# Modulated block: two-direction gated mixing, pooling branch and squared-ReLU feed-forward network

A Trainium2 kernel in Tile, and a series of changes to it. Each change is traced through the code, then its result is given.

The kernel normalises 2,048 tokens of width 1,024, projects them, scans four heads forwards and backwards, adds a pooled branch, and ends in a squared-ReLU feed-forward part that forms seven block products per quad. Most large matmuls run on split high and low F32R parts, accumulate in PSUM, and are evacuated by the scalar and vector engines. Intermediates pass between the phases through DRAM tiles such as `qk_d`, `o_d`, `mod_d`, `h2_d` and `a_d`. Pools hand out slots by tag, and the pools of the mixing half have all ended with `mix.close()`, before those of the feed-forward half open. The waits between engines and DMAs are derived from the recorded reads and writes of each tile.

## The inputs

The reference program's inputs, by name, type and shape:

~~~text
x: float32 [1, 2048, 1024]
c: float32 [1, 1024]
w_ada: float32 [1, 1024, 6144]
b_ada: float32 [1, 6144]
g_mix: float32 [1, 1024]
w_in: float32 [1, 1024, 2576]
b_igate: float32 [1, 2, 4]
b_fgate: float32 [1, 2, 4]
g_head: float32 [1, 512]
w_pool: float32 [1, 4, 128, 128]
pool_scale: float32 [1, 512]
w_out: float32 [1, 1024, 1024]
g_ffn: float32 [1, 1024]
w_ff1: float32 [1, 1024, 4096]
w_ff2: float32 [1, 4096, 1024]
g_final: float32 [1024]
~~~

## The kernel

This version passes the check below. Parts that the changes do not touch are left out, as marked.

~~~python
from contextlib import ExitStack
import concourse.bass as bass
import concourse.tile as tile
from concourse import mybir
from concourse.masks import make_identity
from concourse._compat import with_exitstack
F32 = mybir.dt.float32
F32R = mybir.dt.float32r
BF16 = mybir.dt.bfloat16
AF = mybir.ActivationFunctionType
ALU = mybir.AluOpType
PSUM = bass.MemoryType.PSUM
DRAM = bass.MemoryType.DRAM
P = 128
D = 1024
T = 2048
KT = D // P
NT = T // P
NB = T // 512
H = 4
DFF = 4096
NF = DFF // P
EPS = 1e-6
WIN = (2, 4, 8, 16)
NEG = -1.0e30
EVERY = 2
MODS = (range(16, 20), range(20, 28), range(28, 38), range(38, 48))
VG = 272
@with_exitstack
def block_kernel(ctx, tc, x, x_t, cb, w_ada, b_ada, g_mix, g_ffn, g_head, p_scale, w_col, w_vg,
                 w_v2, w_o, w_1, w_2, w_pool, b_gate, edge, g_fin, out):
    nc = tc.nc
    ve, sc, gp, pe, dma = nc.vector, nc.scalar, nc.gpsimd, nc.tensor, nc.sync.dma_start
    def asf(ap):
        return ap.bitcast(F32)
    dram = ctx.enter_context(tc.tile_pool(name="dram", bufs=1, space=DRAM))
    const = ctx.enter_context(tc.tile_pool(name="const", bufs=1))
    big = ctx.enter_context(tc.tile_pool(name="big", bufs=7))
    mix = ExitStack()
    big8 = mix.enter_context(tc.tile_pool(name="big8", bufs=1))
    wq = mix.enter_context(tc.tile_pool(name="wq", bufs=2))
    wev = mix.enter_context(tc.tile_pool(name="wev", bufs=3))
    wp = mix.enter_context(tc.tile_pool(name="wp", bufs=2))
    psA = mix.enter_context(tc.tile_pool(name="psA", bufs=2, space=PSUM))
    def raw(name, n=D):
        t = wp.tile([P, D], F32, tag="raw", name=name, bufs=3)
        return t[:, :n]
    def evt(name):
        return wev.tile([P, 528], F32, tag="ev", name=name)
    def mm(name):
        return psA.tile([P, 512], F32, tag="mm", name=name)
    def tp(name):
        return psA.tile([P, 512], F32, tag="tp", name=name)
    ident = const.tile([P, P], F32, name="ident")
    make_identity(nc, ident)
    ones = const.tile([P, P], F32, name="ones")
    gp.memset(ones, 1.0)
    mhalf = const.tile([P, 4], F32, name="mhalf")
    gp.memset(mhalf, -0.5)
    def small(name, src, n):
        t = const.tile([P, n], F32, name=name)
        dma(t, src)
        return t
    c_bc = wp.tile([P, D], F32, tag="bc", name="c_bc", bufs=1)
# ... lines 65 to 68 left out
    mod = const.tile([P, 48], F32, name="mod")
    s1 = const.tile([P, KT], F32, name="s1")
    s2 = const.tile([P, KT], F32, name="s2")
    G2 = const.tile([P, 2, P], F32, name="G2")
    rstd2 = const.tile([P, NT], F32, name="rstd2")
    def late_consts():
        return (small("gffn", g_ffn, KT), small("ghead", g_head, H), small("pscale", p_scale, 4),
                small("bgate", b_gate, 2))
    dma_act = nc.scalar.dma_start
    qk_d = [[dram.tile([P, 2, 512], F32, name=f"qkd{h}_{b}") for b in range(NB)] for h in range(H)]
    kw_d = [[dram.tile([P, 4, P], F32, name=f"kwd{h}_{b}") for b in range(NB)] for h in range(H)]
    v_d = [dram.tile([H, P, 4, 129], F32, name=f"vd{b}") for b in range(NB)]
    o_d = [dram.tile([P, H, 512], F32, name=f"od{b}") for b in range(NB)]
    hm_d = [dram.tile([P, H, 512], F32, name=f"hmd{b}") for b in range(NB)]
    yb_d = [dram.tile([P, 4, 512], F32, name=f"ybd{b}") for b in range(NB)]
    ua_d = dram.tile([H * NT, 2, 2, P], F32, name="uad")
    mod_d = dram.tile([48, P], F32, name="modd")
    wo_d = [dram.tile([P, D], F32, name=f"wod{g}") for g in range(4)]
    xa_d = [[dram.tile([P, 2, D], F32, name=f"xad{c}_{q}") for q in range(8)] for c in range(4)]
    h2_d = [dram.tile([P, KT, 512], F32, name=f"h2d{b}") for b in range(NB)]
    th_d = [dram.tile([4, P, 4, 512], F32, name=f"thd{s}") for s in range(2)]
    tw_d = [dram.tile([7, P, 4, 512], F32, name=f"twd{c}") for c in range(4)]
    a_d = [[dram.tile([4, P, 7, 4, P], F32, name=f"ad{c}_{s}") for s in range(2)] for c in range(4)]
    def mod_col(j, w=None):
        if w is None:
            w = raw(f"ada{j}")
        dma(w, w_ada[j])
        ve.scalar_tensor_tensor(w, w, 1.0, c_bc, ALU.mult, ALU.mult, accum_out=mod[:, j:j + 1])
        ve.tensor_tensor(mod[:, j:j + 1], mod[:, j:j + 1], bada[:, j:j + 1], ALU.add)
    def rstd_of(dst, ss, n):
        m = dst.shape[1]
        gp.tensor_scalar(dst, ss, 1.0 / n, EPS, ALU.mult, ALU.add)
        gp.tensor_tensor(dst, dst, mhalf[:, :m], ALU.pow)
    Hh, Hl = [None] * NB, [None] * NB
    with tc.tile_pool(name="pv", bufs=1) as pv, tc.tile_pool(name="psV", bufs=2, space=PSUM) as psV:
        sgc = pv.tile([P, D], F32, tag="xt", name="sgc", bufs=4)
        for n in range(2):
            q = slice(512 * n, 512 * n + 512)
            ps = tp(f"c{n}")
            pe.matmul(ps, ones[0:1, :], c_row[:, q], start=True, stop=True)
            sc.activation(sgc[:, q], ps, AF.Sigmoid)
            ve.tensor_tensor(c_bc[:, q], ps, sgc[:, q], ALU.mult)
        def stats(i, t):
            ss = rstd2[:, i:i + 1]
            junk = evt(f"jk{i}").bitcast(BF16)
            sc.activation(junk[:, :D], t, AF.Square, accum_out=ss)
            rstd_of(ss, ss, D)
            return ss
        def h_tiles(b):
            Hh[b] = big.tile([P, KT, 512], F32R, tag="big", name=f"Hh{b}")
            Hl[b] = (big8 if b == NB - 1 else big).tile([P, KT, 512], F32R, tag="big", name=f"Hl{b}")
        def first_block():
            ts = []
            for i in range(4):
                t = pv.tile([P, D], F32, tag="xt", name=f"xt{i}", bufs=4)
                dma(t, x[i * P:(i + 1) * P, :])
                ts.append(t)
            for i in range(4):
                ve.tensor_scalar(ts[i], ts[i], stats(i, ts[i]), None, ALU.mult)
            h_tiles(0)
            return ts
        def later_block(b):
            dg = evt(f"dg{b}")[:, :512].rearrange("p (j n) -> p j n", j=4)
            for j in range(4):
                i = 4 * b + j
                t = raw(f"xs{i}")
                dma(t, x[i * P:(i + 1) * P, :])
                ve.tensor_scalar(dg[:, j], ident, stats(i, t), None, ALU.mult)
            h_tiles(b)
            xk = []
            for q in range(4):
                t = pv.tile([P, 2, 512], F32, tag="xt", name=f"xk{b}_{q}", bufs=4)
# ... lines 141 to 143 left out
        def rms_rows(b, dg):
            ps = tp(f"rb{b}")
            for j in range(4):
                pe.matmul(ps[:, j * P:(j + 1) * P], ones, dg[:, j], start=True, stop=True)
            return ps
        def split_k(b, k, src):
            hf = pv.tile([P, 512], F32, tag="hf", name=f"hf{b}_{k}", bufs=2)
            sc.activation(hf, src, AF.Identity, bias=mod[:, k:k + 1], scale=s1[:, k:k + 1])
            sc.copy(Hh[b][:, k, :], hf)
            ve.tensor_tensor(Hl[b][:, k, :], hf, asf(Hh[b][:, k, :]), ALU.subtract)
        def norm_first(ts, k):
            ps = tp(f"xT{k}")
            for j in range(4):
                pe.transpose(ps[:, j * P:(j + 1) * P], ts[j][:, k * P:(k + 1) * P], ident)
            split_k(0, k, ps)
        def norm_later(b, rb, xk, k):
            ve.tensor_tensor(xk[k], xk[k], rb, ALU.mult)
            split_k(b, k, xk[k])
        vgh, vgl, v2h, v2l = [], [], [], []
        def vg_weights():
            for p2 in range(KT // 2):
                r = raw(f"vg{p2}", 2 * VG).rearrange("p (a n) -> p a n", a=2)
                dma(r, w_vg[:, 2 * p2:2 * p2 + 2, :])
                hh = pv.tile([P, 2, VG], F32R, name=f"vgh{p2}")
                hl = pv.tile([P, 2, VG], F32R, name=f"vgl{p2}")
# ... lines 169 to 172 left out
            for p4 in range(KT // 4):
                r = raw(f"v2{p4}").rearrange("p (a n) -> p a n", a=4)
                dma(r, w_v2[:, 4 * p4:4 * p4 + 4, :])
                hh = wq.tile([P, 4, 256], F32R, tag="whi", name=f"v2h{p4}")
                hl = wq.tile([P, 4, 256], F32R, tag="wlo", name=f"v2l{p4}")
# ... lines 178 to 182 left out
        def vg_mm(i, k):
# ... lines 184 to 186 left out
            elif k == 0 and i == 3:
                vacc[i] = (tp(f"vgp{i}"), psV.tile([P, 512], F32, tag="v2", name=f"v2p{i}"))
            elif k == 0:
                vacc[i] = (psV.tile([P, 512], F32, tag="vg", name=f"vgp{i}"),
                           psV.tile([P, 512], F32, tag="v2", name=f"v2p{i}"))
# ... lines 192 to 200 left out
        def vg_out(i):
            b, j = divmod(i, 4)
            pa, pb = vacc.pop(i)
            g = G2.rearrange("p w (d h c) -> p d w h c", d=2, h=H)[:, :, :, :, i]
            ve.tensor_copy(g, pa[:, 0:16].rearrange("p (d w h) -> p d w h", d=2, w=2))
            vt = evt(f"vt{i}")[:, :516].rearrange("p (h e) -> p h e", h=H)
            sc.copy(vt[:, 0:2, 0:P], pa[:, 16:VG].rearrange("p (h e) -> p h e", h=2))
            ve.tensor_copy(vt[:, 2:4, 0:P], pb[:, 0:256].rearrange("p (h e) -> p h e", h=2))
            gp.memset(vt[:, :, P:P + 1], 1.0)
            dma(v_d[b][:, :, j, :].rearrange("h p e -> p h e"), vt)
        for k in range(KT):
            if k % 2 == 0:
                ada = big.tile([P, 4, D], F32, tag="big", name=f"ada_{k}")
# ... lines 214 to 235 left out
    gc = gstack.enter_context(tc.tile_pool(name="gc", bufs=1))
    vcol = gc.tile([P, P], F32, name="vcol")
    wkcol = gc.tile([P, P], F32, name="wkcol")
    emcol = gc.tile([P, P], F32, name="emcol")
    decb = gc.tile([P, P], F32, name="decb")
    def gate_rows(pg):
        def gt(name, n=P):
            return pg.tile([P, n], F32, name=name)
# ... lines 244 to 267 left out
        rows = pg.tile([1, 4, P], F32, name="g_rows")
# ... lines 269 to 318 left out
    def col_weights(ci):
        r = raw(f"wr{ci}").rearrange("p (k n) -> p k n", k=KT)
        dma(r, w_col[ci])
        hh = wq.tile([P, KT, P], F32R, tag="whi", name=f"wh{ci}")
        hl = wq.tile([P, KT, P], F32R, tag="wlo", name=f"wl{ci}")
        sc.copy(hh, r)
        ve.tensor_tensor(hl, r, asf(hh), ALU.subtract)
        return hh, hl
    def col_mm(ci, b, w):
        hh, hl = w
        ps = mm(f"c{ci}_{b}")
        for k in range(KT):
            pe.matmul(ps, hh[:, k], Hh[b][:, k], start=k == 0, stop=False)
            pe.matmul(ps, hh[:, k], Hl[b][:, k], start=False, stop=False)
            pe.matmul(ps, hl[:, k], Hh[b][:, k], start=False, stop=k == KT - 1)
            if k in (2, 5, 7):
                yield
        return ps
    def mod_row(j0):
        return mod_d[j0:j0 + KT, :].rearrange("(o a) n -> o (a n)", o=1).broadcast_to([P, D])
    with tc.tile_pool(name="pu", bufs=2) as pu, tc.tile_pool(name="psU", bufs=2, space=PSUM) as psU:
        wpl = pu.tile([P, 4, P], F32, name="wpl", bufs=1)
        dma(wpl, w_pool)
        edgec = pu.tile([P, 64], F32, name="edgec", bufs=1)
        dma(edgec, edge)
        pgs = ExitStack()
        pg = pgs.enter_context(tc.tile_pool(name="pg", bufs=1))
        gates = gate_rows(pg)
        w = col_weights(15)
        for g in (3, 2, 1, 0):
            win = WIN[g]
            hw = win // 2
            u = pu.tile([P, T + 16], F32, tag="u", name=f"u{g}")
            gp.memset(u[:, 0:8], 0.0)
            gp.memset(u[:, T + 8:T + 16], 0.0)
            for b in range(NB):
                cg = col_mm(12 + g, b, w)
                while True:
                    try:
                        next(cg)
                    except StopIteration as e:
                        ps = e.value
                        break
                if b or g < 3:
                    next(gates, None)
                sc.copy(u[:, 8 + 512 * b:8 + 512 * b + 512], ps)
                if b == 1:
                    wn = col_weights(11 + g if g else 4)
            w = wn
            s = pu.tile([P, T + 16], F32, tag="s", name=f"s{g}", bufs=1)
# ... lines 369 to 384 left out
            for n in range(2):
                ps = psU.tile([P, 512], F32, tag="y", name=f"wof{g}_{n}")
                pe.matmul(ps, wpl[:, g], wr[:, 512 * n:512 * n + 512], start=True, stop=True)
                e = evt(f"woe{g}_{n}")[:, :512]
                sc.copy(e, ps)
                dma(wo_d[g][:, 512 * n:512 * n + 512], e)
            for j in MODS[g]:
                mod_col(j)
        pgs.close()
        for k in range(KT):
            ve.scalar_tensor_tensor(s2[:, k:k + 1], mod[:, 32 + k:33 + k], 1.0, gffn[:, k:k + 1],
                                    ALU.add, ALU.mult)
    with tc.tile_pool(name="ps_", bufs=2) as sp, tc.tile_pool(name="psS", bufs=1, space=PSUM) as psS:
        def qk_proj(h, C):
            def k_post(b, ps):
                vt = sp.tile([P, 4, 129], F32, tag="va", name=f"va{h}_{b}", bufs=2)
                dma(vt, v_d[b][h])
                e = evt(f"k{h}_{b}")[:, :512]
                sc.copy(e, ps)
                dma(qk_d[h][b][:, 1, :], e)
                yield
                pt = tp(f"kn{h}_{b}")
                for j in range(4):
                    pe.transpose(pt[:, j * P:(j + 1) * P], e[:, j * P:(j + 1) * P], ident)
                pt = pt.rearrange("p (c e) -> p c e", c=4)
                r0 = h * NT + 4 * b
                kf = evt(f"kf{h}_{b}")[:, :512].rearrange("p (c e) -> p c e", c=4)
                kb = sp.tile([P, 4, P], F32, tag="kb", name=f"kb{h}_{b}", bufs=1)
                r1 = r0 + 64
                ve.tensor_tensor(kb, pt, wkcol[:, r1:r1 + 4].unsqueeze(2).broadcast_to([P, 4, P]), ALU.mult)
                ve.tensor_tensor(kf, pt, wkcol[:, r0:r0 + 4].unsqueeze(2).broadcast_to([P, 4, P]), ALU.mult)
                dma(kw_d[h][b], kf)
                yield
                for j0 in (3, 1):
                    kv = psS.tile([P, 2, 256], F32, tag="kv", name=f"kvb{h}_{4 * b + j0}")
                    for j in (j0, j0 - 1):
                        c = 4 * b + j
                        if c == 0:
                            break
                        kvj = kv[:, j0 - j, 0:129]
                        pe.matmul(kvj, kb[:, j], vt[:, j], start=True, stop=True)
                        Cn = sp.tile([P, 129], F32, tag="Cb", name=f"Cb{h}_{c}", bufs=17)
                        if c == NT - 1:
                            ve.tensor_copy(Cn, kvj)
                        else:
                            ve.scalar_tensor_tensor(Cn, C[c], decb[:, r1 + j:r1 + j + 1], kvj,
                                                    ALU.mult, ALU.add)
                        C[c - 1] = Cn
                    yield
            def q_post(b, ps):
                e = evt(f"q{h}_{b}")[:, :512]
                sc.mul(e, ps, float(P) ** -0.5)
                dma(qk_d[h][b][:, 0, :], e)
            p = iter(())
            if h == 0:
                wk_, wq_ = wn, col_weights(0)
            else:
                wq_, wk_ = col_weights(h), col_weights(4 + h)
            for n in range(2 * NB):
                is_k = (n < NB) == (h == 0)
                b = NB - 1 - n % NB if is_k else n % NB
                g = col_mm(4 + h if is_k else h, b, wk_ if is_k else wq_)
                while True:
                    try:
                        next(g)
                    except StopIteration as e:
                        ps = e.value
                        break
# ... lines 453 to 456 left out
                if is_k:
                    p = k_post(b, ps)
                    next(p)
                else:
                    q_post(b, ps)
            for _ in p:
                yield
        def scan(h, Cb):
            X = {}
            def s0(c):
                b, j = divmod(c, 4)
                if c % 2 == 0:
                    sl = slice(j * P, (j + 2) * P)
                    q2 = sp.tile([P, 2, 2 * P], F32, tag="q2", name=f"q2{h}_{c}")
                    dma(q2, qk_d[h][b][:, :, sl])
                    w2 = sp.tile([P, 2, P], F32, tag="w2", name=f"w2{h}_{c}")
                    dma(w2, kw_d[h][b][:, j:j + 2, :])
                    v2 = sp.tile([P, 2, 129], F32, tag="v2", name=f"v2{h}_{c}")
# ... lines 475 to 478 left out
                ua = sp.tile([P, 2, 2, P], F32, tag="ua", name=f"ua{h}_{c}", bufs=4)
# ... lines 480 to 483 left out
            def s1(c):
                x_ = X[c]
                W, A = x_["W"], x_["A"]
# ... lines 487 to 493 left out
                S = psS.tile([P, 512], F32, tag="S", name=f"S{h}_{c}")
# ... lines 495 to 497 left out
            def s2(c):
# ... lines 499 to 502 left out
                num = psS.tile([P, 2, 256], F32, tag="num", name=f"n{h}_{c}", bufs=2)
# ... lines 504 to 508 left out
                if c < NT - 1:
                    pe.matmul(num[:, 1, 0:129], A[:, 1], Cb[c], start=False, stop=True)
                    kv = psS.tile([P, 2, 256], F32, tag="kv", name=f"kvf{h}_{c}")[:, 0, 0:129]
                    pe.matmul(kv, x_["w"], v, start=True, stop=True)
                    Cn = sp.tile([P, 129], F32, tag="Cf", name=f"Cf{h}_{c}")
                    if c == 0:
                        ve.tensor_copy(Cn, kv)
                    else:
                        ve.scalar_tensor_tensor(Cn, Cf, decb[:, r0:r0 + 1], kv, ALU.mult, ALU.add)
                    X["C"] = Cn
                den = sp.tile([P, 2], F32, tag="den", name=f"den{h}_{c}")
# ... lines 520 to 524 left out
                if a == 0:
                    X["hm"] = sp.tile([P, 2, P], F32, tag="hm", name=f"hm{h}_{c}", bufs=2)
                    X["ss"] = sp.tile([P, 2], F32, tag="ss", name=f"hss{h}_{c}")
# ... lines 528 to 530 left out
                jk = sp.tile([P, P], BF16, tag="jk", name=f"jk{h}_{c}", bufs=1)
# ... lines 532 to 536 left out
            def s3(c):
                b, j = divmod(c, 4)
                hm = X[c]["hm"]
                pt = tp(f"hT{h}_{c}")
                pe.transpose(pt[:, 0:P], hm[:, 0], ident)
                pe.transpose(pt[:, P:2 * P], hm[:, 1], ident)
                if j == 1:
                    X["e"] = sp.tile([P, 512], F32, tag="hme", name=f"hme{h}_{b}", bufs=1)
                e = X["e"]
                sc.mul(e[:, (j - 1) * P:(j + 1) * P], pt[:, 0:2 * P], ghead[:, h:h + 1])
                if j == 3:
                    dma(hm_d[b][:, h, :], e)
# ... lines 549 to 564 left out
        def o_proj(h):
            w = col_weights(8 + h)
            for b in range(NB):
                ps = yield from col_mm(8 + h, b, w)
                e = evt(f"o{h}_{b}")[:, :512]
                sc.copy(e, ps)
                dma_act(o_d[b][:, h, :], e)
        def chain(*gs):
            for g in gs:
                yield from g
        Cb = [None] * NT
        for _ in qk_proj(0, Cb):
            pass
        mt = tp("modT")
        pe.transpose(mt[0:48, 0:P], mod, ident)
        me = evt("modTe")
        sc.copy(me[0:48, 0:P], mt[0:48, 0:P])
        dma(mod_d, me[0:48, 0:P])
        for h in range(H):
            Cn = [None] * NT
            if h + 1 < H:
                fill = qk_proj(h + 1, Cn)
            else:
                fill = chain(*(o_proj(i) for i in range(H)))
            n = 0
# ... lines 590 to 595 left out
            Cb = Cn
    gstack.close()
    mix.close()
    BANK = "xywzxwz"
    NP = len(BANK)
    with (tc.tile_pool(name="pe2", bufs=8) as pe2, tc.tile_pool(name="pal", bufs=8) as pal,
          tc.tile_pool(name="px4", bufs=2) as px4,
          tc.tile_pool(name="pr4", bufs=4) as pr4, tc.tile_pool(name="pf", bufs=1) as pf,
          tc.tile_pool(name="psF", bufs=2, space=PSUM) as psF):
        def e2(name):
            return pe2.tile([P, 512], F32, tag="e2", name=name)
        def r4(name):
            return pr4.tile([P, D], F32, tag="r4", name=name)
        def x4(name):
            return px4.tile([P, D], F32, tag="x4", name=name)
        def row(name, src):
            t = pf.tile([P, D], F32, tag="row", name=name)
            dma(t, src)
            return t
        def j4(name):
            return pf.tile([P, 512], F32, tag="s2", name=name, bufs=8)
        def bank(c, name):
            return psF.tile([P, 512], F32, tag=c, name=name)
        def split(src, name):
            hl = pal.tile([P, 4, P], F32R, tag="al", name=f"{name}l")
            hh = pf.tile([P, 4, P], F32R, tag="ah", name=f"{name}h", bufs=8)
            s3 = src.rearrange("p (k n) -> p k n", k=4)
            sc.copy(hh, s3)
            ve.tensor_tensor(hl, s3, asf(hh), ALU.subtract)
            return hh, hl
        def b_operand(src, name):
            t = big.tile([P, 2, 4, 512], F32R, tag="big", name=name)
            for k in range(0, 4, 2):
                r = r4(f"r{name}_{k}").rearrange("p (k n) -> p k n", k=2)
                dma(r, src[:, k:k + 2])
                sc.copy(t[:, 0, k:k + 2], r)
                ve.tensor_tensor(t[:, 1, k:k + 2], r, asf(t[:, 0, k:k + 2]), ALU.subtract)
            return t
        def b_sums(load, stores):
            rows = [r4(f"j{n}") for n in range(2)]
            b11, b12, b21, b22 = t = [r[:, 512 * n:512 * n + 512] for r in rows for n in range(2)]
            load(t)
            for _ in range(4):
                yield
            T = {}
# ... lines 641 to 646 left out
        def h_sums(s, k):
            lo, hi = h2_d[2 * s], h2_d[2 * s + 1]
            def load(t):
                for n, src in enumerate((lo[:, k], hi[:, k], lo[:, 4 + k], hi[:, 4 + k])):
                    dma(t[n], src)
            return b_sums(load, [th_d[s][n, :, k] for n in range(4)])
        def w_sums(c, k):
            lo, hi = w_2[8 * c + k], w_2[8 * c + 4 + k]
            def load(t):
                for n, src in enumerate((lo[:, 0:512], lo[:, 512:], hi[:, 0:512], hi[:, 512:])):
                    dma(t[n], src)
                    gp.tensor_tensor(t[n], t[n], gt2[:, 512 * (n % 2):512 * (n % 2) + 512], ALU.mult)
                for n, place in ((0, 0), (2, 4), (3, 6)):
                    dma(tw_d[c][place, :, k], t[n])
            return b_sums(load, [tw_d[c][n, :, k] for n in (3, 1, 2, 5)])
        def h_src(s):
            lo, hi, t = h2_d[2 * s], h2_d[2 * s + 1], th_d[s]
            return [lo[:, 0:4], t[1], t[2], t[0], lo[:, 4:8], t[3], hi[:, 4:8]]
        def w_src(c):
            return [tw_d[c][n] for n in range(NP)]
        woh, wol = {}, {}
        def out_weights():
            gt1 = row("gt1", mod_row(16))
            for q in (1, 0):
                hh = big.tile([P, 4, D], F32R, tag="big", name=f"woh{q}")
                hl = big.tile([P, 4, D], F32R, tag="big", name=f"wol{q}")
                for r in range(4):
                    w = r4(f"wo{q}_{r}")
                    dma(w, w_o[r] if q == 0 else wo_d[r])
                    ve.tensor_tensor(w, w, gt1, ALU.mult)
                    sc.copy(hh[:, r], w)
                    ve.tensor_tensor(hl[:, r], w, asf(hh[:, r]), ALU.subtract)
                    woh[4 * q + r], wol[4 * q + r] = hh[:, r], hl[:, r]
        Y, XO, XR = {}, {}, {}
        def y_prep(i):
            b, j = divmod(i, 4)
            def load(name, src):
                t = j4(f"{name}{i}")
                dma(t.rearrange("p (k n) -> p k n", k=4), src[b][:, :, j * P:(j + 1) * P])
                return t
            ob, hb, yb = load("ob", o_d), load("hb", hm_d), load("yb", yb_d)
            sc.activation(ob, ob, AF.Sigmoid)
            ve.tensor_tensor(hb, hb, ob, ALU.mult)
            Y[i] = split(hb, f"ya{i}"), split(yb, f"yb{i}")
        def out_mm(i):
            (ah, al), (bh, bl) = Y.pop(i)
            acc = [bank("wz"[n], f"op{i}_{n}") for n in range(2)]
            for q in range(KT):
                k = (q + 4) % KT
                yh, yl = (bh[:, k - 4], bl[:, k - 4]) if q < 4 else (ah[:, k], al[:, k])
                for m, (y, w) in enumerate(((yh, woh), (yh, wol), (yl, woh))):
                    for n in range(2):
                        pe.matmul(acc[n], y, w[k][:, n * 512:n * 512 + 512], start=q == 0 and m == 0,
                                  stop=q == KT - 1 and m == 2)
            return acc
        def x_rows(i):
            XO[i] = x4(f"xo{i}")
            dma(XO[i], x[i * P:(i + 1) * P, :])
        def out_post(i, acc):
            xt = XO.pop(i)
            for n in range(2):
                s_ = slice(n * 512, n * 512 + 512)
                ve.tensor_tensor(xt[:, s_], acc[n], xt[:, s_], ALU.add)
            dma(xa_d[0][4 * (i // 8) + i % 4][:, i // 4 % 2], xt)
            junk = e2(f"xj{i}").bitcast(BF16)
            sc.activation(junk, xt, AF.Square, accum_out=rstd2[:, i:i + 1])
            rstd_of(rstd2[:, i:i + 1], rstd2[:, i:i + 1], D)
            xr = r4(f"xr{i}")
            ve.tensor_scalar(xr, xt, rstd2[:, i:i + 1], None, ALU.mult)
            XR[i] = xr
        def tile_T(i):
            b, j = divmod(i, 4)
            src = XR.pop(i)
            for q in range(2):
                pt = bank("xy"[q], f"h2T{i}_{q}")
                for r in range(4):
                    k = 4 * q + r
                    pe.transpose(pt[:, r * P:(r + 1) * P], src[:, k * P:(k + 1) * P], ident)
                hf = e2(f"h2f{i}_{q}")
                for r in range(4):
                    k = 4 * q + r
                    sc.activation(hf[:, r * P:(r + 1) * P], pt[:, r * P:(r + 1) * P], AF.Identity,
                                  bias=mod[:, 24 + k:25 + k], scale=s2[:, k:k + 1])
                dma(h2_d[b][:, 4 * q:4 * q + 4, j * P:(j + 1) * P], hf.rearrange("p (r n) -> p r n", r=4))
        def product(ps, A, B, start):
            (ah, al), (bh, bl) = A, (B[:, 0], B[:, 1])
            for k in range(4):
                for n, (a, b) in enumerate(((ah, bh), (ah, bl), (al, bh))):
                    pe.matmul(ps, a[:, k], b[:, k], start=start and k == 0 and n == 0,
                              stop=k == 3 and n == 2, skip_group_check=not start)
        class First:
            def __init__(self, s, c, i):
                self.s, self.c, self.i = s, c, i
                self.name = f"f{s}{c}{i}"
            def load(self):
                self.rows = []
                for r in range(2):
                    t = (x4, r4)[r](f"{self.name}w{r}")
                    dma(t, w_1[8 * self.c + 4 * r + self.i])
                    self.rows.append(t)
            def prep(self):
                n, A = self.name, []
                self.A = A
                lo, hi = self.rows
                a11, a12, a21, a22 = lo[:, :512], lo[:, 512:], hi[:, :512], hi[:, 512:]
                def s_(k):
                    return pf.tile([P, 512], F32, tag="s2", name=f"{n}s{k}", bufs=8)
                A.append(split(a11, f"{n}0"))
                yield
                s1, s2_ = s_(1), s_(2)
                ve.tensor_tensor(s1, a21, a22, ALU.add)
                ve.tensor_tensor(s2_, s1, a11, ALU.subtract)
                A.append(split(s2_, f"{n}1"))
                yield
                s3 = s_(3)
                ve.tensor_tensor(s3, a11, a21, ALU.subtract)
                A.append(split(s3, f"{n}2"))
                yield
                A.append(split(s1, f"{n}3"))
                yield
                A.append(split(a12, f"{n}4"))
                yield
                A.append(split(a22, f"{n}5"))
                yield
                ve.tensor_tensor(s2_, a12, s2_, ALU.subtract)
                A.append(split(s2_, f"{n}6"))
                yield
            def post(self, p, ps):
                n = self.name
                def relu2(dst, src):
                    sc.activation(dst, src, AF.Relu)
                    sc.activation(dst, dst, AF.Square)
                def store(o, t):
                    dma(a_d[self.c][self.s][:, :, o, self.i, :].rearrange("j p t -> p j t"),
                        t.rearrange("p (j t) -> p j t", j=4))
                if p == 0:
                    self.m1 = e2(f"{n}m")
                    sc.copy(self.m1, ps)
                elif p == 1:
                    self.u2 = e2(f"{n}u")
# ... lines 787 to 799 left out
                elif p == 5:
# ... lines 801 to 803 left out
                    store(4, self.c21)
                else:
                    c12 = self.u2
                    ve.tensor_tensor(c12, ps, self.u2, ALU.add)
                    relu2(c12, c12)
                    def sums():
                        t1, t3 = e2(f"{n}t1"), e2(f"{n}t3")
                        ve.tensor_tensor(t1, c12, self.c22, ALU.add)
                        store(3, t1)
                        ve.tensor_tensor(t3, self.c11, c12, ALU.subtract)
                        store(2, t3)
                        t2 = c12
                        ve.tensor_tensor(t2, t1, self.c11, ALU.subtract)
                        store(1, t2)
                        t4 = e2(f"{n}t4")
                        ve.tensor_tensor(t4, self.c21, t2, ALU.subtract)
                        store(6, t4)
                    return sums
        class Second:
            def __init__(self, c, s, j):
                self.c, self.s, self.j = c, s, j
                self.q = 4 * s + j
                self.name = f"g{c}{s}{j}"
            def load(self):
                self.rows = []
                for p in range(3):
                    self.load_a(p)
            def load_a(self, p):
                r = j4(f"{self.name}r{p}")
                dma(r, a_d[self.c][self.s][self.j, :, p].rearrange("p i t -> p (i t)"))
                self.rows.append(r)
            def prep(self):
                n, A = self.name, []
                self.A = A
                self.acc = [f(f"{n}acc{h}") for h, f in enumerate((x4, r4))]
                for p in range(NP):
                    if p + 3 < NP:
                        self.load_a(p + 3)
                    A.append(split(self.rows[p], f"{n}{p}"))
                    if p == 2:
                        for h in range(2):
                            dma(self.acc[h], xa_d[self.c][self.q][:, h])
                    yield
            def post(self, p, ps):
                n, acc = self.name, self.acc
                c11, c12, c21, c22 = (acc[h][:, 512 * g:512 * g + 512] for h in range(2) for g in range(2))
                def add(dst, src):
                    ve.tensor_tensor(dst, src, dst, ALU.add)
                if p == 0:
                    self.m1 = e2(f"{n}m")
                    sc.copy(self.m1, ps)
                elif p == 1:
                    self.u2 = e2(f"{n}u")
# ... lines 857 to 867 left out
                elif p == 5:
                    add(c21, ps)
                    if self.c == 3:
                        self.final(1)
                    else:
                        dma(xa_d[self.c + 1][self.q][:, 1], acc[1])
                else:
                    add(c12, ps)
                    if self.c == 3:
                        self.final(0)
                    else:
                        dma(xa_d[self.c + 1][self.q][:, 0], acc[0])
            def final(self, h):
                dst = self.acc[h]
                t = 8 * self.s + 4 * h + self.j
                ss = pf.tile([P, 1], F32, tag="ss", name=f"ss{t}", bufs=2)
                junk = e2(f"fj{t}").bitcast(BF16)
                sc.activation(junk, dst, AF.Square, accum_out=ss)
                rstd_of(ss, ss, D)
                for g in range(2):
                    q = slice(512 * g, 512 * g + 512)
                    ve.scalar_tensor_tensor(dst[:, q], dst[:, q], ss, gfin[:, q], ALU.mult, ALU.mult)
                    dma(out[t * P:(t + 1) * P, q], dst[:, q])
        sets = [([First(s, c, i) for c in range(4) for i in range(4)], h_src(s), f"hb{s}") for s in range(2)]
        sets += [([Second(c, s, j) for s in range(2) for j in range(4)], w_src(c), f"wb{c}") for c in range(4)]
        quads = [(q, m) for m in range(len(sets)) for q in sets[m][0]]
        jobs = [(h_sums, 1, k) for k in range(4)] + [(w_sums, c, k) for c in range(4) for k in range(4)]
        jobs = {2 + 9 * n + (18 if n > 10 else 0): job for n, job in enumerate(jobs)}
        HB = []
        def token_operand(p):
            HB.append(b_operand(h_src(0)[p], f"hb0_{p}"))
        for i in range(2):
            x_rows(i)
            y_prep(i)
        out_weights()
        work = iter(())
        for i in range(NT):
            if i == NT - 1:
                for n in range(2):
                    quads[n][0].load()
            acc = out_mm(i)
            if i == NT - 1:
                tile_T(i - 1)
                for p in (3, 4):
                    token_operand(p)
                for _ in quads[0][0].prep():
                    pass
                out_post(i, acc)
                break
            out_post(i, acc)
            if i + 2 < NT:
                x_rows(i + 2)
                y_prep(i + 2)
            if i:
                tile_T(i - 1)
            if i >= 8:
                for _ in work:
                    pass
                if i < 12:
                    work = h_sums(0, i - 8)
                    next(work)
                else:
                    token_operand(i - 12)
        for p in (5, 6):
# ... lines 932 to 935 left out
        active = []
        for n, (q, m) in enumerate(quads):
            if m == 2 and gfin is None:
                gfin = row("gfin", g_fin.broadcast_to([P, D]))
            last = n + 1 < len(quads) and quads[n + 1][1] != m
            nxt = quads[n + 1][0].prep() if n + 1 < len(quads) else iter(())
            if last:
                ops[m + 1] = []
            q.ps = {}
            for p in range(NP):
# ... lines 946 to 957 left out
                if p == 4 and n + 2 < len(quads):
                    quads[n + 2][0].load()
                if NP * n + p in jobs:
                    f, *args = jobs[NP * n + p]
                    active.append(f(*args))
                for job in active:
                    next(job, None)
_OUT = (T, D)
def _layout(a):
    import numpy as np
    def cols(v):
        return np.ascontiguousarray(v.reshape(-1, P).T)
    w_in = a["w_in"][0].reshape(KT, P, 2576).transpose(1, 0, 2)
    order = list(range(0, 1024, P)) + list(range(1536, 2048, P)) + list(range(2064, 2576, P))
    edge = np.ones((4, 16), np.float32)
    for g, w in enumerate(WIN):
        h = w // 2
        for t in range(h):
# ... lines 976 to 981 left out
    d = {
# ... lines 983 to 994 left out
        "w_o": a["w_out"][0].reshape(KT, P, D),
        "w_1": a["w_ff1"][0].reshape(KT, P, NF, P).transpose(2, 1, 0, 3).reshape(NF, P, D),
        "w_2": a["w_ff2"][0].reshape(NF, P, D),
        "w_pool": a["w_pool"][0].transpose(2, 0, 1),
# ... lines 999 to 1003 left out
def kernel(**inputs):
# ... lines 1005 to 1009 left out
    for name, v in _layout({k: np.asarray(v) for k, v in inputs.items()}).items():
        arrays[f"in_{name}"] = v
        args.append(nc.dram_tensor(f"in_{name}", v.shape, mybir.dt.from_np(v.dtype),
                                   kind="ExternalInput").ap())
    args.append(nc.dram_tensor("out_0_dram", _OUT, F32, kind="ExternalOutput").ap())
# ... lines 1015 to 1019 left out
~~~

## The check

Each version is built for the chip and then run in the instruction-level simulator with its race detector on. The run must end, and the outputs must be finite and agree with the reference within bounds. A version can fail by a data race (a PSUM bank conflict among them), a semaphore race, a deadlock, NaN or inf, wrong values, a read of memory that it has not written, or a refusal by the build. The simulator fills memory that was never written with NaN and refuses most reads of bytes that still belong to an earlier tile. Tile gives a tile its slot at its first write; tiles of one tag take their slots in the order in which the code first writes them, while other ready work may be reordered; a deadlock over slots is found when the kernel is built.

## Change 1, to the kernel above

This one passes the check and is taken as given; a later change starts from it.

~~~diff
--- before.py
+++ after.py
@@ -39,14 +39,13 @@
     mix = ExitStack()
     big8 = mix.enter_context(tc.tile_pool(name="big8", bufs=1))
     wq = mix.enter_context(tc.tile_pool(name="wq", bufs=2))
-    wev = mix.enter_context(tc.tile_pool(name="wev", bufs=3))
     wp = mix.enter_context(tc.tile_pool(name="wp", bufs=2))
     psA = mix.enter_context(tc.tile_pool(name="psA", bufs=2, space=PSUM))
     def raw(name, n=D):
         t = wp.tile([P, D], F32, tag="raw", name=name, bufs=3)
         return t[:, :n]
     def evt(name):
-        return wev.tile([P, 528], F32, tag="ev", name=name)
+        return wp.tile([P, 528], F32, tag="ev", name=name, bufs=3)
     def mm(name):
         return psA.tile([P, 512], F32, tag="mm", name=name)
     def tp(name):
~~~

## Change 2, on top of change 1

~~~diff
--- before.py
+++ after.py
@@ -73,7 +73,6 @@
     def late_consts():
         return (small("gffn", g_ffn, KT), small("ghead", g_head, H), small("pscale", p_scale, 4),
                 small("bgate", b_gate, 2))
-    dma_act = nc.scalar.dma_start
     qk_d = [[dram.tile([P, 2, 512], F32, name=f"qkd{h}_{b}") for b in range(NB)] for h in range(H)]
     kw_d = [[dram.tile([P, 4, P], F32, name=f"kwd{h}_{b}") for b in range(NB)] for h in range(H)]
     v_d = [dram.tile([H, P, 4, 129], F32, name=f"vd{b}") for b in range(NB)]
@@ -393,6 +392,11 @@
         for k in range(KT):
             ve.scalar_tensor_tensor(s2[:, k:k + 1], mod[:, 32 + k:33 + k], 1.0, gffn[:, k:k + 1],
                                     ALU.add, ALU.mult)
+        mt = tp("modT")
+        pe.transpose(mt[0:48, 0:P], mod, ident)
+        me = evt("modTe")
+        sc.copy(me[0:48, 0:P], mt[0:48, 0:P])
+        dma(mod_d, me[0:48, 0:P])
     with tc.tile_pool(name="ps_", bufs=2) as sp, tc.tile_pool(name="psS", bufs=1, space=PSUM) as psS:
         def qk_proj(h, C):
             def k_post(b, ps):
@@ -567,7 +571,7 @@
                 ps = yield from col_mm(8 + h, b, w)
                 e = evt(f"o{h}_{b}")[:, :512]
                 sc.copy(e, ps)
-                dma_act(o_d[b][:, h, :], e)
+                dma(o_d[b][:, h, :], e)
         def chain(*gs):
             for g in gs:
                 yield from g
@@ -598,15 +602,11 @@
     BANK = "xywzxwz"
     NP = len(BANK)
     with (tc.tile_pool(name="pe2", bufs=8) as pe2, tc.tile_pool(name="pal", bufs=8) as pal,
-          tc.tile_pool(name="px4", bufs=2) as px4,
-          tc.tile_pool(name="pr4", bufs=4) as pr4, tc.tile_pool(name="pf", bufs=1) as pf,
-          tc.tile_pool(name="psF", bufs=2, space=PSUM) as psF):
+          tc.tile_pool(name="pf", bufs=1) as pf, tc.tile_pool(name="psF", bufs=2, space=PSUM) as psF):
         def e2(name):
             return pe2.tile([P, 512], F32, tag="e2", name=name)
         def r4(name):
-            return pr4.tile([P, D], F32, tag="r4", name=name)
-        def x4(name):
-            return px4.tile([P, D], F32, tag="x4", name=name)
+            return pf.tile([P, D], F32, tag="r4", name=name, bufs=6)
         def row(name, src):
             t = pf.tile([P, D], F32, tag="row", name=name)
             dma(t, src)
@@ -676,7 +676,7 @@
                     sc.copy(hh[:, r], w)
                     ve.tensor_tensor(hl[:, r], w, asf(hh[:, r]), ALU.subtract)
                     woh[4 * q + r], wol[4 * q + r] = hh[:, r], hl[:, r]
-        Y, XO, XR = {}, {}, {}
+        Y, XR = {}, {}
         def y_prep(i):
             b, j = divmod(i, 4)
             def load(name, src):
@@ -698,11 +698,9 @@
                         pe.matmul(acc[n], y, w[k][:, n * 512:n * 512 + 512], start=q == 0 and m == 0,
                                   stop=q == KT - 1 and m == 2)
             return acc
-        def x_rows(i):
-            XO[i] = x4(f"xo{i}")
-            dma(XO[i], x[i * P:(i + 1) * P, :])
         def out_post(i, acc):
-            xt = XO.pop(i)
+            xt = r4(f"xo{i}")
+            dma(xt, x[i * P:(i + 1) * P, :])
             for n in range(2):
                 s_ = slice(n * 512, n * 512 + 512)
                 ve.tensor_tensor(xt[:, s_], acc[n], xt[:, s_], ALU.add)
@@ -740,7 +738,7 @@
             def load(self):
                 self.rows = []
                 for r in range(2):
-                    t = (x4, r4)[r](f"{self.name}w{r}")
+                    t = r4(f"{self.name}w{r}")
                     dma(t, w_1[8 * self.c + 4 * r + self.i])
                     self.rows.append(t)
             def prep(self):
@@ -834,7 +832,7 @@
             def prep(self):
                 n, A = self.name, []
                 self.A = A
-                self.acc = [f(f"{n}acc{h}") for h, f in enumerate((x4, r4))]
+                self.acc = [r4(f"{n}acc{h}") for h in range(2)]
                 for p in range(NP):
                     if p + 3 < NP:
                         self.load_a(p + 3)
@@ -895,9 +893,8 @@
         HB = []
         def token_operand(p):
             HB.append(b_operand(h_src(0)[p], f"hb0_{p}"))
-        for i in range(2):
-            x_rows(i)
-            y_prep(i)
+        y_prep(0)
+        y_prep(1)
         out_weights()
         work = iter(())
         for i in range(NT):
@@ -915,7 +912,6 @@
                 break
             out_post(i, acc)
             if i + 2 < NT:
-                x_rows(i + 2)
                 y_prep(i + 2)
             if i:
                 tile_T(i - 1)
~~~

The change adds an earlier store of transposed mod to mod_d, keeps the later one, moves o_d stores to the sync queue, merges x4 and r4 into six "r4" slots and loads x in out_post. Two things are to be checked: whether no "r4" first write waits on a release coded behind it, and whether both mod_d stores carry complete mod columns and precede the mod_row reads.

The six "r4" slots replace two of `px4` and four of `pr4`. Of the former `x4` tiles at most two are held at once: the `w0` or `acc0` tiles of two neighbouring quads, while `xo` lives only inside `out_post`. The others fill four: in the token loop `XR[i - 1]`, `xr` and two `h_sums` rows; in the steps one `w1` for each of two quads and two job rows. At `i == NT - 1` the four `First` rows stand beside `XR[14]`, which makes five. The job keys jump from 92 to 119, around the set change at steps 105 to 111. So each first write finds a slot released by work coded ahead of it.

The `mod_col(j)` loop covers columns 16 to 47 and ends before the new block. No printed line between the two blocks writes `mod`, so both transpose the same 48 columns and store the same rows. Both stand ahead of `mix.close()`, and `gt1 = row("gt1", mod_row(16))` stands behind it. The recorded accesses to `mod_d` order store, store and read.

Verdict: it passes the check.

Result: the version passed the check.

## Change 3, on top of change 2

~~~diff
--- before.py
+++ after.py
@@ -392,11 +392,6 @@
         for k in range(KT):
             ve.scalar_tensor_tensor(s2[:, k:k + 1], mod[:, 32 + k:33 + k], 1.0, gffn[:, k:k + 1],
                                     ALU.add, ALU.mult)
-        mt = tp("modT")
-        pe.transpose(mt[0:48, 0:P], mod, ident)
-        me = evt("modTe")
-        sc.copy(me[0:48, 0:P], mt[0:48, 0:P])
-        dma(mod_d, me[0:48, 0:P])
     with tc.tile_pool(name="ps_", bufs=2) as sp, tc.tile_pool(name="psS", bufs=1, space=PSUM) as psS:
         def qk_proj(h, C):
             def k_post(b, ps):
@@ -578,11 +573,6 @@
         Cb = [None] * NT
         for _ in qk_proj(0, Cb):
             pass
-        mt = tp("modT")
-        pe.transpose(mt[0:48, 0:P], mod, ident)
-        me = evt("modTe")
-        sc.copy(me[0:48, 0:P], mt[0:48, 0:P])
-        dma(mod_d, me[0:48, 0:P])
         for h in range(H):
             Cn = [None] * NT
             if h + 1 < H:
~~~

The change deletes both blocks that transpose mod into the "modT" tile, copy it to "modTe" and store that in mod_d. Two things are to be checked: whether the readers that take mod directly, such as tile_T and the s2 computation, still find every column they use written, and whether mod_d is written before out_weights reads it through mod_row(16).

The `s2` loop reads `mod[:, 32 + k:33 + k]`, columns 32 to 39, and `tile_T` reads `mod[:, 24 + k:25 + k]`, columns 24 to 31. The `mod_col(j)` calls over `MODS[g]` write 38 to 47, 28 to 37, 20 to 27 and 16 to 19, all coded ahead of the `s2` loop. `mod` is a `const` tile in SBUF with a slot of its own, so these direct readers find their columns written.

`mod_d` is other memory, a DRAM tile of `[48, P]`. In the version it starts from, `dma(mod_d, me[0:48, 0:P])` stands twice; both go, and no printed line stores to `mod_d` any more. `mod_row` remains: `out_weights` opens with `gt1 = row("gt1", mod_row(16))`, whose `dma(t, src)` reads rows 16 to 23, eight times 128 values, broadcast to 128 partitions. No store exists for that load to wait on. Every value it fetches from `mod_d` is the NaN of never-written memory.

Verdict: it produces NaN or inf.

Result: the version produced NaN or inf.

~~~text
NonfiniteError: modd_145 has 131072 nan elements, 100%
~~~

## Change 4, on top of change 2

~~~diff
--- before.py
+++ after.py
@@ -392,11 +392,6 @@
         for k in range(KT):
             ve.scalar_tensor_tensor(s2[:, k:k + 1], mod[:, 32 + k:33 + k], 1.0, gffn[:, k:k + 1],
                                     ALU.add, ALU.mult)
-        mt = tp("modT")
-        pe.transpose(mt[0:48, 0:P], mod, ident)
-        me = evt("modTe")
-        sc.copy(me[0:48, 0:P], mt[0:48, 0:P])
-        dma(mod_d, me[0:48, 0:P])
     with tc.tile_pool(name="ps_", bufs=2) as sp, tc.tile_pool(name="psS", bufs=1, space=PSUM) as psS:
         def qk_proj(h, C):
             def k_post(b, ps):
@@ -744,7 +739,9 @@
             def prep(self):
                 n, A = self.name, []
                 self.A = A
-                lo, hi = self.rows
+                lo, hi = r4(f"{n}w0"), r4(f"{n}w1")
+                dma(lo, w_1[8 * self.c + self.i])
+                dma(hi, w_1[8 * self.c + 4 + self.i])
                 a11, a12, a21, a22 = lo[:, :512], lo[:, 512:], hi[:, :512], hi[:, 512:]
                 def s_(k):
                     return pf.tile([P, 512], F32, tag="s2", name=f"{n}s{k}", bufs=8)
~~~

The change removes the earlier of two mod_d stores and makes First.prep allocate and load its own two r4 tiles, while First.load still fills self.rows. Two things are to be checked: whether the "r4" tiles of First.load and First.prep get slots, in first-write order, without waiting on work coded later, and whether the remaining mod_d store precedes every mod_row read.

`First.load` still writes two "r4" tiles, but `prep` no longer reads `self.rows`. Nothing touches these tiles after their DMA, so each gives its slot back without any later work. `prep` takes `lo` and `hi` and loads the same rows, `8 * self.c + self.i` and four further. For `quads[0]` the whole `prep` is drained before `out_post(i, acc)` takes `xo` and `xr`. In the steps the tiles held for later code are the pair of the one `prep` in `nxt`, two rows of a job and, at the start, perhaps `XR[15]`: at most five of six. The sixth slot serves a `load` tile, which ends by itself. In the `Second` sets two `acc` pairs hold four.

One `dma(mod_d, me[0:48, 0:P])` remains, behind the drained `qk_proj(0, Cb)`. All `mod_col(j)` calls over `MODS` are coded earlier, in the `pu` block, so its columns 16 to 47 are complete. `mod_row(16)` is read in `out_weights`, behind `mix.close()`, and that load waits for the store through the accesses recorded on `mod_d`.

Verdict: it passes the check.

Result: the version passed the check.

## Change 5, to the kernel above

~~~diff
--- before.py
+++ after.py
@@ -568,18 +568,13 @@
                 ps = yield from col_mm(8 + h, b, w)
                 e = evt(f"o{h}_{b}")[:, :512]
                 sc.copy(e, ps)
-                dma_act(o_d[b][:, h, :], e)
+                dma(o_d[b][:, h, :], e)
         def chain(*gs):
             for g in gs:
                 yield from g
         Cb = [None] * NT
         for _ in qk_proj(0, Cb):
             pass
-        mt = tp("modT")
-        pe.transpose(mt[0:48, 0:P], mod, ident)
-        me = evt("modTe")
-        sc.copy(me[0:48, 0:P], mt[0:48, 0:P])
-        dma(mod_d, me[0:48, 0:P])
         for h in range(H):
             Cn = [None] * NT
             if h + 1 < H:
~~~

The change issues the o_d stores of o_proj through nc.sync instead of nc.scalar, and deletes the block that transposes mod and stores it in mod_d. Two things are to be checked: whether each o_d store follows its sc.copy and lands before y_prep loads that block, and whether mod_d holds the transposed mod when mod_row(16) is read for gt1.

In `o_proj`, `sc.copy(e, ps)` writes the "ev" tile and `dma(o_d[b][:, h, :], e)` reads it; `y_prep` later loads the block through `load("ob", o_d)`. Both DMAs now come from the sync queue. The Trainium skill, in "DMA: Bandwidth & Descriptors", states that a shared queue does not order two DMAs and that the completion semaphore does. The waits here come from the recorded accesses to `e` and `o_d[b]`, whichever engine issues, so copy, store and load stay in order.

The removed block held `dma(mod_d, me[0:48, 0:P])`, the only printed store to `mod_d`. `mod` itself stays complete in SBUF, but nothing carries it to the DRAM tile. `out_weights` then runs `gt1 = row("gt1", mod_row(16))`: rows 16 to 23 of `mod_d`, 1,024 values, are read as one row for each of 128 partitions. With no writer recorded the load has no store to `mod_d` to wait for. The whole read of `mod_d` returns the NaN of unwritten memory, ahead of `ve.tensor_tensor(w, w, gt1, ALU.mult)`.

Verdict: it produces NaN or inf.

Result: the version produced NaN or inf.

~~~text
NonfiniteError: modd_148 has 131072 nan elements, 100%
~~~
